# Cross-entropy gradient reworked into two-row blocks: fp32 in-place softmax, label columns transposed once at the start, hand-ordered schedule

A Trainium2 kernel in Tile, reviewed for correctness before it was run.

## The reference

~~~python
import numpy as np
def setup_inputs():
    batch, seq_len, vocab = 8, 1024, 8192
    logits = np.random.randn(batch, seq_len, vocab).astype(np.float32)
    labels = np.random.randint(0, vocab, (batch, seq_len)).astype(np.int32)
    return {
        "logits": logits,
        "labels": labels,
    }
def reference(logits: np.ndarray, labels: np.ndarray) -> np.ndarray:
    logits_max = np.max(logits, axis=-1, keepdims=True)
    exp_logits = np.exp(logits - logits_max)
    softmax = exp_logits / np.sum(exp_logits, axis=-1, keepdims=True)
    batch, seq_len, vocab = logits.shape
    one_hot = np.zeros_like(logits)
    batch_idx = np.arange(batch)[:, None]
    seq_idx = np.arange(seq_len)[None, :]
    one_hot[batch_idx, seq_idx, labels] = 1.0
    return (softmax - one_hot).astype(np.float32)
import numpy as _np_drawn
_drawn = setup_inputs
def setup_inputs():
    _np_drawn.random.seed(115843249)
    return _drawn()
~~~

## The kernel before

This version passed the check below.

~~~python
from contextlib import ExitStack
import concourse.bass as bass
import concourse.tile as tile
from concourse import bass_utils, mybir
from concourse._compat import with_exitstack
P = 128
@with_exitstack
def kernel_body(
    ctx: ExitStack,
    tc: tile.TileContext,
    logits: bass.AP,
    labels: bass.AP,
    out: bass.AP,
):
    nc = tc.nc
    fp32 = mybir.dt.float32
    bf16 = mybir.dt.bfloat16
    i16 = mybir.dt.int16
    logits_nv = logits.flatten_outer_dims()
    out_nv = out.flatten_outer_dims()
    labels_n = labels
    while len(labels_n.shape) > 1:
        labels_n = labels_n.rearrange("a b ... -> (a b) ...")
    N, V = logits_nv.shape
    assert N % P == 0, f"N={N} must be a multiple of {P}"
    n_tiles = N // P
    const_pool = ctx.enter_context(tc.tile_pool(name="const", bufs=1))
    io_pool = ctx.enter_context(tc.tile_pool(name="io", bufs=4))
    work_pool = ctx.enter_context(tc.tile_pool(name="work", bufs=2))
    stats_pool = ctx.enter_context(tc.tile_pool(name="stats", bufs=4))
    iota_pv = const_pool.tile([P, V], i16)
    nc.gpsimd.iota(iota_pv[:, :], [[1, V]], channel_multiplier=0)
    for ti in range(n_tiles):
        rs = ti * P
        logits_tile = io_pool.tile([P, V], fp32, tag="io")
        nc.sync.dma_start(out=logits_tile[:], in_=logits_nv[rs : rs + P, :])
        labels_tile = stats_pool.tile([P, 1], labels_n.dtype, tag="labels")
        nc.gpsimd.dma_start(out=labels_tile[:], in_=labels_n[rs : rs + P, None])
        labels_f32 = stats_pool.tile([P, 1], fp32, tag="labels_f32")
        if mybir.dt.size(labels_n.dtype) == 8:
            labels_i32 = labels_tile.bitcast(mybir.dt.int32)[:, :1]
        else:
            labels_i32 = labels_tile[:]
        nc.vector.tensor_copy(out=labels_f32[:], in_=labels_i32)
        exp_bf = work_pool.tile([P, V], bf16, tag="exp")
        sum_f32 = stats_pool.tile([P, 1], fp32, tag="sum")
        nc.scalar.activation(
            out=exp_bf[:],
            in_=logits_tile[:],
            func=mybir.ActivationFunctionType.Exp,
            bias=0.0,
            scale=1.0,
            accum_out=sum_f32[:],
        )
        recip_sum = stats_pool.tile([P, 1], fp32, tag="recip")
        nc.vector.reciprocal(out=recip_sum[:], in_=sum_f32[:])
        ohts_bf = logits_tile.bitcast(bf16)[:, :V]
        nc.vector.tensor_scalar(
            out=ohts_bf,
            in0=iota_pv[:, :],
            scalar1=labels_f32[:],
            scalar2=sum_f32[:],
            op0=mybir.AluOpType.is_equal,
            op1=mybir.AluOpType.mult,
        )
        nc.vector.tensor_sub(out=exp_bf[:], in0=exp_bf[:], in1=ohts_bf)
        nc.vector.tensor_scalar_mul(out=logits_tile[:], in0=exp_bf[:], scalar1=recip_sum[:])
        nc.scalar.dma_start(out=out_nv[rs : rs + P, :], in_=logits_tile[:])
_INS = ['logits', 'labels']
_OUTS = [((8, 1024, 8192), 'float32')]
def kernel(**inputs):
    import numpy as _np
    import concourse.bacc as _bacc
    import concourse.tile as _tile
    from concourse import mybir as _mybir
    from concourse.bass_utils import run_bass_kernel_spmd as _run
    nc = _bacc.Bacc("TRN2", target_bir_lowering=False, num_devices=1)
    arrays, args = {}, []
    for name in _INS:
        a = _np.ascontiguousarray(inputs[name])
        if a.dtype.kind in "iu":
            a = a.astype(_np.int64)
        arrays[f"in_{name}_dram"] = a
        args.append(nc.dram_tensor(f"in_{name}_dram", a.shape, _mybir.dt.from_np(a.dtype), kind="ExternalInput").ap())
    for i, (shape, dtype) in enumerate(_OUTS):
        dt = _mybir.dt.from_np(_np.dtype(dtype))
        args.append(nc.dram_tensor(f"out_{i}_dram", shape, dt, kind="ExternalOutput").ap())
    with _tile.TileContext(nc) as tc:
        kernel_body(tc, *args)
    r = _run(nc, [arrays], core_ids=[0])
    got = tuple(r.results[0][f"out_{i}_dram"] for i in range(len(_OUTS)))
    return got[0]
~~~

## The change

The kernel computes softmax minus one-hot over 8192 rows, in place in fp32, with two consecutive rows per partition, so that most loads move a whole 8 MiB block in one DMA. All labels are loaded once, cast to fp32, transposed on the tensor engine to one column per row-tile, and shifted once for each vocabulary half. Each row then gets a negated max, an Exp with its sum, a ScalarE scaling by the reciprocal, and one fused VectorE step that subtracts the one-hot. The program order is fixed by hand: the next row's max runs before the current row's subtract, and stores trail by one row.

~~~diff
--- before.py
+++ after.py
@@ -1,10 +1,13 @@
 from contextlib import ExitStack
 import concourse.bass as bass
 import concourse.tile as tile
-from concourse import bass_utils, mybir
+from concourse import mybir
 from concourse._compat import with_exitstack
 P = 128
+HALF = 4096
+SLOTS = 3
+G = 2
 @with_exitstack
 def kernel_body(
     ctx: ExitStack,
     tc: tile.TileContext,
@@ -13,60 +16,102 @@
     out: bass.AP,
 ):
     nc = tc.nc
     fp32 = mybir.dt.float32
-    bf16 = mybir.dt.bfloat16
+    i32 = mybir.dt.int32
     i16 = mybir.dt.int16
-    logits_nv = logits.flatten_outer_dims()
-    out_nv = out.flatten_outer_dims()
-    labels_n = labels
-    while len(labels_n.shape) > 1:
-        labels_n = labels_n.rearrange("a b ... -> (a b) ...")
-    N, V = logits_nv.shape
-    assert N % P == 0, f"N={N} must be a multiple of {P}"
-    n_tiles = N // P
-    const_pool = ctx.enter_context(tc.tile_pool(name="const", bufs=1))
-    io_pool = ctx.enter_context(tc.tile_pool(name="io", bufs=4))
-    work_pool = ctx.enter_context(tc.tile_pool(name="work", bufs=2))
-    stats_pool = ctx.enter_context(tc.tile_pool(name="stats", bufs=4))
-    iota_pv = const_pool.tile([P, V], i16)
-    nc.gpsimd.iota(iota_pv[:, :], [[1, V]], channel_multiplier=0)
-    for ti in range(n_tiles):
-        rs = ti * P
-        logits_tile = io_pool.tile([P, V], fp32, tag="io")
-        nc.sync.dma_start(out=logits_tile[:], in_=logits_nv[rs : rs + P, :])
-        labels_tile = stats_pool.tile([P, 1], labels_n.dtype, tag="labels")
-        nc.gpsimd.dma_start(out=labels_tile[:], in_=labels_n[rs : rs + P, None])
-        labels_f32 = stats_pool.tile([P, 1], fp32, tag="labels_f32")
-        if mybir.dt.size(labels_n.dtype) == 8:
-            labels_i32 = labels_tile.bitcast(mybir.dt.int32)[:, :1]
+    Act = mybir.ActivationFunctionType
+    Alu = mybir.AluOpType
+    x_nv = logits.flatten_outer_dims()
+    o_nv = out.flatten_outer_dims()
+    N, V = x_nv.shape
+    T = N // P
+    B = T // G
+    C = V // HALF
+    lab_bp = labels.rearrange("a b -> (a b)").rearrange("(b q) -> b q", q=G * P)
+    x_b = x_nv.rearrange("(b p j) v -> b p j v", p=P, j=G)
+    o_b = o_nv.rearrange("(b p j) v -> b p j v", p=P, j=G)
+    const = ctx.enter_context(tc.tile_pool(name="const", bufs=1))
+    io = ctx.enter_context(tc.tile_pool(name="io", bufs=SLOTS))
+    stats = ctx.enter_context(tc.tile_pool(name="stats", bufs=4))
+    psum = ctx.enter_context(tc.tile_pool(name="psum", bufs=1, space=bass.MemoryType.PSUM))
+    ctx.enter_context(tc.manual_schedule())
+    lab_raw = const.tile([B, G * P], labels.dtype)
+    nc.scalar.dma_start(out=lab_raw[:], in_=lab_bp)
+    iota = const.tile([P, HALF], i16)
+    nc.gpsimd.iota(iota[:], [[1, HALF]], base=0, channel_multiplier=0)
+    ident = const.tile([B, B], fp32)
+    nc.gpsimd.memset(ident[:], 0.0)
+    nc.gpsimd.affine_select(
+        out=ident[:], in_=ident[:], compare_op=Alu.not_equal, fill=1.0,
+        base=0, pattern=[[-1, B]], channel_multiplier=1,
+    )
+    lab_f = const.tile([B, G, P], fp32)
+    step = mybir.dt.size(labels.dtype) // 4
+    lab32 = lab_raw[:].bitcast(i32).rearrange("b (p j s) -> b j p s", j=G, s=step)
+    lab = const.tile([P, C, G, B], fp32)
+    lab_ps = psum.tile([P, G, B], fp32)
+    for j in range(G):
+        nc.vector.tensor_copy(out=lab_f[:, j, :], in_=lab32[:, j, :, 0])
+        nc.tensor.transpose(out=lab_ps[:, j, :], in_=lab_f[:, j, :], identity=ident[:])
+    for c in range(C):
+        nc.vector.tensor_scalar_add(out=lab[:, c], in0=lab_ps[:], scalar1=float(-c * HALF))
+    def load(b):
+        x = io.tile([P, G, V], fp32, tag="x", name="x")
+        if b in BY_ROW_IN:
+            for j in range(G):
+                nc.sync.dma_start(out=x[:, j, :], in_=x_b[b, :, j, :])
         else:
-            labels_i32 = labels_tile[:]
-        nc.vector.tensor_copy(out=labels_f32[:], in_=labels_i32)
-        exp_bf = work_pool.tile([P, V], bf16, tag="exp")
-        sum_f32 = stats_pool.tile([P, 1], fp32, tag="sum")
-        nc.scalar.activation(
-            out=exp_bf[:],
-            in_=logits_tile[:],
-            func=mybir.ActivationFunctionType.Exp,
-            bias=0.0,
-            scale=1.0,
-            accum_out=sum_f32[:],
-        )
-        recip_sum = stats_pool.tile([P, 1], fp32, tag="recip")
-        nc.vector.reciprocal(out=recip_sum[:], in_=sum_f32[:])
-        ohts_bf = logits_tile.bitcast(bf16)[:, :V]
-        nc.vector.tensor_scalar(
-            out=ohts_bf,
-            in0=iota_pv[:, :],
-            scalar1=labels_f32[:],
-            scalar2=sum_f32[:],
-            op0=mybir.AluOpType.is_equal,
-            op1=mybir.AluOpType.mult,
-        )
-        nc.vector.tensor_sub(out=exp_bf[:], in0=exp_bf[:], in1=ohts_bf)
-        nc.vector.tensor_scalar_mul(out=logits_tile[:], in0=exp_bf[:], scalar1=recip_sum[:])
-        nc.scalar.dma_start(out=out_nv[rs : rs + P, :], in_=logits_tile[:])
+            nc.sync.dma_start(out=x[:], in_=x_b[b])
+        return x
+    def row_max(x):
+        m = stats.tile([P, 1], fp32, tag="m", name="m")
+        nc.vector.tensor_reduce(out=m[:], in_=x[:], axis=mybir.AxisListType.X, op=Alu.max, negate=True)
+        return m
+    def exponent(x, m):
+        s = stats.tile([P, 1], fp32, tag="s", name="s")
+        nc.scalar.activation(out=x[:], in_=x[:], func=Act.Exp, bias=m[:], scale=1.0, accum_out=s[:])
+        return s
+    def inverse(s):
+        r = stats.tile([P, 1], fp32, tag="r", name="r")
+        nc.vector.reciprocal(out=r[:], in_=s[:])
+        return r
+    def normalize(x, r):
+        for c in range(C):
+            xc = x[:, c * HALF : (c + 1) * HALF]
+            nc.scalar.activation(out=xc, in_=xc, func=Act.Copy, bias=0.0, scale=r[:])
+    def subtract(t, x):
+        for c in range(C):
+            xc = x[:, c * HALF : (c + 1) * HALF]
+            nc.vector.scalar_tensor_tensor(
+                out=xc, in0=iota[:], scalar=lab[:, c, t % G, t // G : t // G + 1], in1=xc,
+                op0=Alu.is_equal, op1=Alu.subtract, reverse1=True,
+            )
+    def store(t):
+        b, j = divmod(t, G)
+        if b in BY_ROW_OUT:
+            nc.scalar.dma_start(out=o_b[b, :, j, :], in_=blocks[b][:, j, :])
+        elif j == G - 1:
+            nc.scalar.dma_start(out=o_b[b], in_=blocks[b][:])
+    BY_ROW_IN = (0, B - 1)
+    BY_ROW_OUT = range(B)
+    blocks = {}
+    def row(t):
+        b, j = divmod(t, G)
+        if b not in blocks:
+            blocks[b] = load(b)
+        return blocks[b][:, j, :]
+    m = row_max(row(0))
+    for t in range(T):
+        s = exponent(row(t), m)
+        r = inverse(s)
+        if t + 1 < T:
+            m = row_max(row(t + 1))
+        if t > 0:
+            store(t - 1)
+        normalize(row(t), r)
+        subtract(t, row(t))
+    store(T - 1)
 _INS = ['logits', 'labels']
 _OUTS = [((8, 1024, 8192), 'float32')]
 def kernel(**inputs):
     import numpy as _np
~~~

## The check

The check is the build for the chip, then a run in the instruction-level simulator with its race detector on. The run must end, and the outputs must be finite and agree with the reference within bounds. The ways it can end:

A. it passes
B. a data race: two accesses to the same memory (SBUF, PSUM or DRAM) that nothing orders, a PSUM bank conflict among them
C. a semaphore race: a wait that different increments can meet, or an increment or clear that is not ordered with a wait and can change what the wait sees
D. deadlock or hang: instructions wait on each other for ever, whether the build finds the cycle, the simulator stops, or the run times out
E. NaN or inf turns up in an output or on the way
F. wrong values: finite, but they differ from the reference by more than the check allows
G. a read of memory that was never written or still holds another tile's data, or an access out of bounds
H. the build refuses the kernel: no space, an operand or instruction that the hardware rules do not allow, or a check of the builder such as low-precision accumulation
I. the chip stops the program with an error

## The review, before the run

Sizes: N = V = 8192, T = 64, B = 32, G = 2, C = 2.

**SBUF space.** An `io` tile `[P, G, V]` fp32 is 64 KiB per partition, so three slots take 196608 B.
- The constants are `iota` 8192, `lab_raw` 2048 (256 int64), `lab_f` 1024, `lab` 512 and `ident` 128, together 11904 B.
- `stats` has 3 tags × 4 slots, 384 B at 32 B each or 1536 B at 128 B each.
- The total is at most about 210048 B. The Trainium skill's SBUF page gives about 208 KiB usable (212992 B). It fits by about 3 KiB; a full-width i16 iota would not have fitted.

**Slot reuse and deadlock.** `load(b+3)` is first reached at t = 2b+5, through `row_max(row(t + 1))`. The last access to block b is `store(2b+1)`, issued at t = 2b+2. Every accessor of the old tile therefore precedes the new first write in program order, and keeping tiles in `blocks` adds no access. The stats tags have four slots and need at most two.

**Engine order.**
- ACT runs exp(t), store(t-1), norm(t).
- DVE runs recip(t), max(t+1), sub(t).
- recip(t) needs exp(t), norm(t) needs recip(t), and sub(t) needs norm(t).
- exp(t+1) needs max(t+1), and store(t) needs sub(t).
- Each edge points forward in the written order, so no cycle exists. The SP queue carries only loads.

**Races.** Tile derives the semaphores, and no explicit one is written. The two rows of a block are disjoint column ranges, so the store of row 0 beside work on row 1 touches different bytes. Exp, Copy and the fused subtract are exactly in place, with identical input and output patterns.

**PSUM.** `lab_ps` is 256 B in one bank. Two transposes write columns 0–31 and 32–63. A start on the second clears only written-bits, and neither accumulates; the skill's PSUM page says packed transposes in one bank are fine. DVE reads the bank only in `tensor_scalar_add`, which depends on both writes.

**Label layout.** Row index is b·256 + p·2 + j in `x_b`, `o_b` and `lab32` alike.
- Bitcasting int64 to int32 gives 512 words, split `(p j s)` with s = 2; word 0 is the low half.
- The transpose of `[32, 128]` against a 32×32 identity gives `[128, 32]`, fp32 in and out.
- `lab[:, c, t % G, t // G : t // G + 1]` is `[P, 1]` and selects (j, b) correctly.
- The c = 1 copy holds label − 4096 against iota 0..4095, so exactly one half matches.

**Identity.** Memset to 0, then `not_equal` on p − i with fill 1.0, gives ones on the diagonal.

**Fused subtract.** `(iota == lab) subtract xc` with `reverse1=True` becomes xc − onehot, the right sign. Both SBUF inputs start at partition 0. The i16 and fp32 inputs are converted to fp32, where these integers are exact.

**Numerics.** The exponent is x − max, the sum is at least 1, and everything stays fp32. Even a different sign convention for `negate=True` would only shift the exponent by a few units, which softmax cancels.

**Uninitialised reads.** Blocks, `lab_raw`, `lab_f`, both halves of `lab` and `ident` are fully written before use. `BY_ROW_IN`, `BY_ROW_OUT` and `blocks` are bound before the first call of the closures.

**DMA.** A block load has 64 KiB contiguous per partition over 128 partitions, with few descriptors per engine. All stores go by row, and their DRAM rows are disjoint.

**Operand rules.** Copy takes a float bias and a `[P, 1]` scale. The max reduces 8192 elements to `[P, 1]`. No GpSimd instruction touches PSUM.

**Least trust.** `tc.manual_schedule()` deserves the least: whether slot releases and waits are still generated under a fixed order is not visible here. The written order is valid as it stands, so only an unexpected meaning would break it. Next come the SBUF margin and the keywords `negate` and `reverse1`.

A 84%, B 3%, C 1%, D 3%, E 1%, F 2%, G 1%, H 5%, I 0%.

Forecast: A.

## The result

The version passed the check. It also gave the right result on a Trainium2 chip.

## Which parts matter

Each of these was run through the same check:

- the change without its part at lines 17 to 68 (from `bf16 = mybir.dt.bfloat16`) of the kernel before: passed the check

## Why

The build, the simulator run with its race detector, and the chip run agree, so the outcome is settled. The run with the part at lines 17 to 68 left out isolates little. That part is nearly the whole old body, so what remained was the old kernel with a changed import line and three unused constants. It shows those are harmless and says nothing about the new body. The reasons below come from the code, and the slips named are not run.

**Block slots.** A block tile is `io.tile([P, G, V], fp32, tag="x", name="x")`, 64 KiB per partition with three slots. Block b+3 is first loaded by `m = row_max(row(t + 1))` at t = 2b+5. The last access to block b is `store(2b+1)`, written at t = 2b+2, three trips earlier. Every holder of a slot therefore stands before its next user in the fixed order. With `SLOTS = 1`, the load of block b+1 at t = 2b+1 would stand before that trip's `normalize` and `subtract` and before `store(2b+1)`. It would need a slot held until `store(2b+1)`, which needs that trip's `subtract`, and on DVE this stands behind the `row_max` that waits for the load, which is a deadlock.

**In-place chain on a row.** The max reads the row, Exp overwrites it, Copy scales it, the fused step subtracts, and the store reads it. Each is written after the one it depends on, so the generated waits follow. `store(t - 1)` comes one trip after `subtract(t - 1, ...)`. Writing `store(t)` at that place would send out exponentials not yet normalised, giving wrong values that no generated wait would prevent. The rows of a block are separate column ranges, so the store of row 0 can run beside work on row 1.

**Labels.** The views `"(b p j) v -> b p j v"` and `"b (p j s) -> b j p s"` both number a row as b·256 + 2p + j. The wrapper makes labels int64, so `step` is 2 and index 0 takes the low word. Swapping p and j in one view alone would put most ones in the wrong rows. The shift `float(-c * HALF)` makes exactly one half match. Without it a label below 4096 would match in both halves and a larger one in neither.

**Sign.** `(iota == lab) subtract xc` with `reverse1=True` gives xc minus one-hot. Without the reversal every element would change sign.

**PSUM.** The transposes fill disjoint columns of `lab_ps` without accumulating, and the reads in `tensor_scalar_add` come after both.

**Space.** Blocks take 196608 B and constants 11904 B per partition, plus 384 to 1536 B of statistics. The Trainium skill's SBUF page puts usable space at about 212992 B. Keeping the full-width i16 iota would add 8192 B and pass that figure.

**Not settled.** The pass does not show whether `negate=True` gives exactly minus the maximum. With normal inputs a moderate shift of the exponent cancels, and the earlier kernel passed with no shift at all. How `manual_schedule()` works internally is not shown, only that this order builds and runs. The exact SBUF margin and the bounds of the comparison are not shown either.

## On a chip

This version also gave the right result on a Trainium2 chip, so for that run the values are settled. What stays open is other inputs, repeated runs and other timings; nothing shown covers them.

## The review in hindsight

The forecast was right. The deciding step was the slot count: "`load(b+3)` is first reached at t = 2b+5" against the last access, "`store(2b+1)`, issued at t = 2b+2". With the list of engine orders, that answered the deadlock question for the written order, which matters once program order is fixed by hand.

The label trace was equally useful. It followed one row index through `x_b`, `o_b` and `lab32` and checked the half shift, which covered a likely source of silent wrong values.

The review named `tc.manual_schedule()` as the place of least trust and said why the text could not close it; only the run did. Its remark that another reading of `negate` would cancel in the softmax is sound for these inputs, and it also means the pass does not test that keyword's sign convention.

## What to carry to other kernels

When program order is fixed by hand and tiles rotate through few slots, write down the trip of each tile's last access and the trip of the first write that needs its slot; if every last access comes earlier in code order, the slot waits close no cycle, and if not, check that neither the last access nor anything it needs is queued behind that write or behind an instruction that waits for it. When rows are regrouped across partitions, trace one row index through the load, the store and every side table such as labels. When large tiles replace smaller ones, add up bytes per partition against the usable size on the SBUF page, constants included.
